# A change to a kernel

A Trainium2 kernel in Tile. Each change is traced through the code before it is run; then its result is given, and at the end why.

## The inputs

From the reference program:

~~~python
D_MODEL = 1024
BATCH = 1
SEQ = 256
DEPTH = 2
HEAD_DIM = 64
N_SB = 6
N_DSA = 6
N_IDX = 8
IDX_DIM = 64
TOPK_MAX = 256
N_HG = 4
HG_DK = 128
HG_DV = 64
D_FF = 4 * D_MODEL
ROPE_THETA = 500000.0
ROT_DIM = HEAD_DIM // 4
Q_BLOCK = 128
HG_CHUNK = 64
EPS = 1e-6
F_MIN = 1e-12
NEG = -1e30
W_SB = N_SB * HEAD_DIM
W_DSA = N_DSA * HEAD_DIM
W_HF = N_HG * HG_DK
W_HV = N_HG * HG_DV
IDX_SCALE = (IDX_DIM * N_IDX) ** -0.5
SPLITS = (W_SB, W_SB, W_SB,
          W_DSA, HEAD_DIM, HEAD_DIM,
          N_IDX * IDX_DIM, IDX_DIM, N_IDX,
          W_HF, W_HF, W_HV, W_HV,
          D_MODEL, D_MODEL, D_MODEL)
D_IN = sum(SPLITS)
DEPTH_2 = 1
MEM_LEN = 256
GRID_W = 64
NA_HEADS = D_MODEL // (2 * HEAD_DIM)
NA_WIN_ROWS = 8
NA_WIN_COLS = 16
DIL_PAIRS = ((128, 1), (512, 4), (2048, 16))
DIL_GROUPS = len(DIL_PAIRS)
DIL_HEADS_PER_GROUP = D_MODEL // (4 * HEAD_DIM)
DIL_HEADS = DIL_GROUPS * DIL_HEADS_PER_GROUP
DIL_BLOCK = 128
MEM_HEADS = 4
T5_BUCKETS = 32
T5_MAX_DIST = 1024
def setup_inputs(seed=0):
    out = dict(first_inputs(seed))
    for name, value in second_inputs(seed + 1).items():
        if name != "x":
            out[name + "_2"] = value
    return out
def setup_inputs(seed=0):
    import zlib
    import numpy as np
    out = dict(_drawn_inputs(seed))
    spreads = {}
    factors = {'norm_mix': 3.234,
     'qn_dsa': 5.829,
     'kn_dsa': 6.961,
     'hgrn_lb': 3.562,
     'hgrn_onorm': 4.469,
     'g_mix_2': 8.0,
     'qk_gain_2': 4.251,
     't5_table_2': 4.041,
     'g_mem_2': 8.0,
     'b_r1_2': 64.0,
     'b_r2_2': 34.768,
     'na_rpb_2': 4.558,
     'g_ffn_2': 8.0}
    for name, (base, spread) in spreads.items():
        noise = np.random.default_rng([zlib.crc32(name.encode()), seed]).standard_normal(out[name].shape)
        drawn = base * np.exp(spread * noise) if base else spread * noise
        out[name] = jnp.asarray(drawn.astype(out[name].dtype))
    for name, factor in factors.items():
        out[name] = (out[name] * factor).astype(out[name].dtype)
    return out
~~~

## The kernel

This version passes the check below. Parts that the changes do not touch are left out, as marked.

~~~python
import math
from contextlib import ExitStack
import numpy as np
import concourse.bass as bass
import concourse.tile as tile
from concourse import mybir
from concourse._compat import with_exitstack
F32 = mybir.dt.float32
F32R = mybir.dt.float32r
BF16 = mybir.dt.bfloat16
U8 = mybir.dt.uint8
U32 = mybir.dt.uint32
# ... lines 13 to 17 left out
T = 256
D = 1024
# ... lines 20 to 26 left out
NE = 32
# ... lines 28 to 40 left out
C_MIX, C_MLP, C_MIX2, C_FFN2, C_MEM, C_LB, C_ON, C_QK, N_COLS = 0, 16, 32, 40, 48, 56, 64, 66, 72
R_QN, R_KN, R_BR, N_ROWS = 0, 128, 256, 292
def _constants():
    i = np.arange(128)
    c = {}
    c["ident"] = np.eye(128)
    c["suffix"] = i[:, None] >= i[None, :]
    c["ones"] = np.ones((128, 128))
    c["before"] = i[:, None] < i[None, :]
    c["sbneg"] = np.where(i[:, None] < i[None, :], 0.0, NEG)
    c["causneg"] = np.where(i[None, :] <= i[:, None], 0.0, NEG)
    mats, sels = [], []
    for h in LEVELS:
        m = np.zeros((128, 128))
        for p in range(128):
            r = p // (2 * h) * 2 * h + h - 1
            if p > r:
# ... lines 58 to 72 left out
    at, o = {}, 0
    order = [k for k in c if k not in LATE] + list(LATE)
    for k in order:
        at[k] = (o, c[k].shape[1])
        o += c[k].shape[1]
    return at, np.concatenate([np.asarray(c[k], np.float32) for k in order], axis=1)
LATE = ("lev", "sel", "suffix")
CONST_AT, CONSTS = _constants()
N_KEEP = CONST_AT["lev"][0]
class Core:
    def __init__(self, tc, ctx, a, ring=4):
        self.tc, self.nc, self.a, self.ctx = tc, tc.nc, a, ctx
        nc = self.nc
        self.const = ctx.enter_context(tc.tile_pool(name="const", bufs=1))
        self.tiny = ctx.enter_context(tc.tile_pool(name="tiny", bufs=6))
        self.ring = ctx.enter_context(tc.tile_pool(name="ring", bufs=ring))
        self.dram = ctx.enter_context(tc.tile_pool(name="dram", bufs=1, space=bass.MemoryType.DRAM))
        self.psum = ctx.enter_context(tc.tile_pool(name="psum", bufs=8, space=PSUM))
        self.cst = self.const.tile([128, N_KEEP], F32, name="cst")
        self.cols = self.const.tile([128, N_COLS], F32, name="cols")
        self.rows = self.const.tile([128, N_ROWS], F32, name="rows")
        self.half = self.const.tile([128, 16], F32, name="half")
        nc.gpsimd.memset(self.half, -0.5)
        self.x = self.const.tile([128, 2, D], F32, name="x")
        self.tasks, self.of_table, self.set = [], [], None
    def open_dense(self, low, high):
        pool = lambda ctx, name, bufs, **side: ctx.enter_context(
            self.tc.tile_pool(name=name, bufs=bufs, reuse_waits="tile", **side))
        self.p8 = pool(self.ctx, "p8", 3, side="right")
        self.split_p = pool(low, "split", 4, side="right")
        self.xt = pool(self.ctx, "xt", 1)
        self.p4 = pool(self.ctx, "p4", 8)
        self.p2 = pool(high, "p2", 10)
# ... lines 106 to 112 stand in the diff
    def t4(self, name, dt=F32):
        return self.p4.tile([128, 1024], dt, tag="s4", name=name)
    def t2(self, name, dt=F32):
        return self.p2.tile([128, 512], dt, tag="s2", name=name)
    def load_consts(self):
        nc = self.nc
        x = self.a["x"].rearrange("(t p) d -> p t d", p=128)
        for t in range(2):
            nc.sync.dma_start(self.x[:, t], x[:, t])
        nc.sync.dma_start(self.cst[:, :128], self.a["consts"][:, :128])
        nc.sync.dma_start(self.cols, self.a["cols"])
    def load_later(self):
        nc, pin = self.nc, self.tc.keep_in_program_order
        pin(nc.gpsimd.dma_start(self.rows, self.a["rows"].to_broadcast([128, N_ROWS])))
        pin(nc.gpsimd.dma_start(self.cst[:, 128:], self.a["consts"][:, 128:N_KEEP]))
    def start(self, gen, rate=1):
        self.tasks.append([gen, rate, 0])
    def step(self):
        for task in list(self.tasks):
            task[2] += task[1]
            while task[2] >= 1:
                task[2] -= 1
# ... lines 135 to 137 left out
    def until(self, reached):
        while not reached():
            assert self.tasks
            self.step()
    def run(self, chunks):
        for _ in self.stream(chunks):
            self.step()
        self.until(lambda: not self.tasks)
    def c(self, name):
        o, n = CONST_AT[name]
        return self.cst[:, o:o + n]
    def ps(self, name="ps"):
        return self.psum.tile([128, 512], F32, tag="ps", name=name)
    def load(self, src, kt, n):
        w = self.ring.tile([128, 2048], F32, tag="w", name="w")
        v = w[:, :kt * n].rearrange("p (k n) -> p k n", n=n)
        if len(src.shape) == 2:
            self.nc.sync.dma_start(v, src.rearrange("(k p) n -> p k n", p=128))
        else:
            for g in range(src.shape[1]):
                m = src.shape[2]
                self.nc.sync.dma_start(v[:, :, g * m:g * m + m], src[:, g].rearrange("(k p) n -> p k n", p=128))
        return v
    def split(self, v):
        nc, k, n = self.nc, v.shape[1], v.shape[2]
# ... lines 163 to 169 left out
    def split_rows(self, v):
        k = v.shape[1]
# ... lines 172 to 184 left out
    def stream(chunks):
        cur = None
        for nxt in chunks:
# ... lines 188 to 193 left out
    def mark(act):
        yield
        act()
    def proj_rows(self, src, n, xs, kt, done, by_tile=False):
# ... lines 198 to 201 left out
        def chunk(k0, k1):
            w, cut = self.split_rows(src() if callable(src) else self.load(src[k0 * 128:k1 * 128], k1 - k0, n))
# ... lines 204 to 219 left out
    def proj_cols(self, src, n, xs, kt, done, early=None):
# ... lines 221 to 227 left out
        def chunk(i):
            blocks = min(per, nb - i)
            v = self.load(src[:, i * 128:(i + blocks) * 128], kt, blocks * 128)
# ... lines 231 to 252 left out
    def rstd(self, out, ms):
        nc = self.nc
        self.tc.keep_in_program_order(nc.gpsimd.tensor_scalar(out, ms, EPS, None, op0=ALU.add))
# ... lines 256 to 263 left out
    def norm(self, gain):
        nc = self.nc
        parts, ready = [], set()
        def task(t):
# ... lines 268 to 272 left out
            ms, rs = self.small(1, "ms"), self.small(1, "rs")
# ... lines 274 to 299 left out
    def late_norm(self, gain, rows=None, parts=None):
        nc = self.nc
        parts, ready = parts or [], []
        rows = rows or [self.x[:, t] for t in range(2)]
# ... lines 304 to 322 left out
        def factor(t, rs=None):
            junk = self.t4("junk")
            ms, rs = self.small(1, "ms"), rs or self.small(1, "rs")
            nc.scalar.activation(junk, rows[t], AF.Square, scale=1.0 / 32, accum_out=ms)
            self.rstd(rs, ms)
            return rs
# ... lines 329 to 331 left out
    def to_parts(self, hi, lo, ps, gain=None):
        if gain is None:
            self.nc.scalar.activation(hi, ps, AF.Copy)
            self.nc.vector.tensor_sub(lo, ps, hi)
        else:
            self.nc.scalar.activation(hi, ps, AF.Identity, scale=gain)
            self.nc.vector.scalar_tensor_tensor(lo, ps, gain, hi, op0=ALU.mult, op1=ALU.subtract)
    def add_x(self, t, c0, ps, factor=None):
        x = self.x[:, t, c0:c0 + ps.shape[1]]
        if factor is None:
            self.nc.vector.tensor_add(x, x, ps)
        else:
            self.nc.vector.scalar_tensor_tensor(x, ps, factor, x, op0=ALU.mult, op1=ALU.add)
    def heads_T(self, out, nb, get, wait=0, order=None, gain=None):
        nc = self.nc
        copy = dict(func=AF.Copy) if gain is None else dict(func=AF.Identity, scale=gain)
        for _ in range(wait):
            yield
        for b0 in range(0, nb, 2):
            m = min(2, nb - b0)
            ps = self.ps().rearrange("p (m t) -> p m t", m=2)
            for b in range(m):
                for t in range(2):
                    ins = nc.tensor.transpose(ps[:, b, t * 128:t * 128 + 128], get(t, b0 + b), self.c("ident"))
                    if b0 == b == t == 0:
                        self.tc.keep_in_program_order(ins)
            for b in range(m):
                o = order and order[b0 + b]
                if o:
                    nc.scalar.activation(out[:, b0 + b].rearrange(o[1], **o[2]), ps[:, b].rearrange(o[0], **o[2]), **copy)
                elif order:
                    nc.scalar.activation(out[:, b0 + b], ps[:, b], **copy)
            if not order:
                nc.scalar.activation(out[:, b0:b0 + m], ps[:, :m], **copy)
            yield
    def softmax(self, lg, raw=None):
        nc, m = self.nc, lg.shape[1]
        mx, sm, rc = self.small(m, "mx"), self.small(m, "sm"), self.small(m, "rc")
        src, scale = (lg, 1.0) if raw is None else (raw, 0.125)
        nc.vector.tensor_reduce(mx, src, axis=AX.X, op=ALU.max, negate=True)
        if raw is not None:
            nc.vector.tensor_scalar(mx, mx, scale, None, op0=ALU.mult)
        for j in range(m):
            self.act(lg[:, j], src[:, j], AF.Exp, bias=mx[:, j:j + 1], scale=scale, accum_out=sm[:, j:j + 1])
        yield
        nc.vector.reciprocal(rc, sm)
        for j in range(m):
            nc.vector.tensor_scalar(lg[:, j], lg[:, j], rc[:, j:j + 1], None, op0=ALU.mult)
        yield
    def table(self, name):
# ... lines 382 to 384 left out
        load = self.nc.scalar.preload_act_table_set if isinstance(name, str) else self.nc.scalar.preload_act_table
        ins = self.tc.keep_in_program_order(load(name))
        for of in self.of_table:
# ... lines 388 to 401 left out
class Memory:
    def __init__(self, core, km, vm):
        self.k, self.nc, self.km, self.vm = core, core.nc, km, vm
    def load(self):
        k, a = self.k, self.k.a
        self.rows = [k.t4("mem") for _ in range(2)]
        for t in range(2):
            self.nc.scalar.dma_start(self.rows[t], a["mem"][t * 128:t * 128 + 128])
    def norm(self):
        k = self.k
        parts = [k.blocks(k.t8(n, F32R).rearrange("p (k t) -> p k t", t=T)) for n in ("memh", "meml")]
        self.xs = k.late_norm(C_MEM, self.rows, parts)
# ... lines 414 to 418 left out
        self.rs = [k.tiny.tile([128, 1], F32, tag="rs_mem", name="rs_mem", bufs=2) for _ in range(2)]
        for t in range(2):
            self.xs.factor(t, self.rs[t])
    def project(self):
        k, nc, a = self.k, self.nc, self.k.a
        raw = {}
        def done(t, ps):
# ... lines 426 to 428 left out
            nc.scalar.activation(x, ps[:, :256], AF.Copy, scale=self.rs[t])
            nc.scalar.activation(sq, x, AF.Square, scale=0.125)
            nc.scalar.activation(self.vm[:, t], ps[:, 256:], AF.Copy, scale=self.rs[t])
            ms, rs = k.small(4, "ms"), k.small(4, "rs")
            nc.vector.tensor_reduce(ms, sq.rearrange("p (h n) -> p h n", n=64), axis=AX.X, op=ALU.add)
            k.rstd(rs, ms)
            xh = x.rearrange("p (h n) -> p h n", n=64)
            nc.vector.tensor_mul(xh, xh, rs[:, :, None].to_broadcast([128, 4, 64]))
            if t:
                k.start(k.heads_T(self.km, 2, lambda t, b: raw["k"][:, 0, t, b * 128:b * 128 + 128], WAIT_X["km"],
                                  gain=k.cols[:, C_QK + 5:C_QK + 6]))
        return k.proj_rows(a["w_mem_kv_2"], 512, lambda t=None, k=8: self.xs(t), 8, done)
class First:
    def __init__(self, core, ctx):
        self.k, self.nc, tc = core, core.nc, core.tc
        self.t8, self.t4, self.t2 = core.t8, core.t4, core.t2
        self.once = ctx.enter_context(tc.tile_pool(name="once", bufs=1))
        self.oT = ctx.enter_context(tc.tile_pool(name="oT", bufs=1))
    def load(self):
        self.raw = []
        for name in ("lev", "sel", "suffix"):
            o, n = CONST_AT[name]
            for i in range(o, o + n, 512):
                self.raw.append(self.t2("raw")[:, :min(512, o + n - i)])
                self.k.tc.keep_in_program_order(
                    self.nc.gpsimd.dma_start(self.raw[-1], self.k.a["consts"][:, i:i + self.raw[-1].shape[1]]))
    def prepare(self):
        k, nc = self.k, self.nc
        self.lev = self.once.tile([128, 1536], F32R, name="lev")
        self.sel = self.once.tile([128, 192], U8, name="sel")
        self.sums = self.once.tile([128, 2, 128], F32R, name="sums")
# ... lines 460 to 464 left out
        e = self.once.tile([128, 4, 4], F32, name="e_lb")
        self.lb = self.once.tile([128, 2, 4], F32, name="lb")
        self.oml = self.once.tile([128, 2, 4], F32, name="oml")
# ... lines 468 to 478 left out
        nc.vector.tensor_scalar(self.oml, self.lb, -1.0, 1.0, op0=ALU.mult, op1=ALU.add)
    def hgrn_project(self, l, w, xs):
        k, nc = self.k, self.nc
        st = {}
        def tile(name):
            if name not in st:
                st[name] = self.t4(name).rearrange("p (h t) -> p h t", h=4)
            return st[name]
# ... lines 487 to 490 left out
        def f_done(i, ps):
            f = self.t2("sf").rearrange("p (h t) -> p h t", h=2)
            k.sigmoid(f, ps)
            for j in range(2):
                h = i + j
                nc.vector.tensor_scalar(f[:, j], f[:, j], self.oml[:, l, h:h + 1], self.lb[:, l, h:h + 1],
                                        op0=ALU.mult, op1=ALU.add)
            nc.vector.tensor_scalar(tile("hk")[:, i:i + 2], f, -1.0, 1.0, op0=ALU.mult, op1=ALU.add)
# ... lines 499 to 509 left out
        return ([k.mark(lambda: k.table(AF.Sigmoid))] + k.proj_rows(w[:, 3272:3784], 512, xs, 8, v_done)
                + k.proj_cols(w[:, 2760:3272], 512, xs, 8, f_done)
                + k.proj_cols(w[:, 2248:2760], 512, xs, 8, q_done) + [k.mark(begin)])
    def hgrn(self, l, st):
# ... lines 514 to 544 left out
        def scale(t, lev):
# ... lines 546 to 550 left out
            for half, src in ((0, hk), (1, hq)):
                zz = z[:, :, j].rearrange("p h (b u w) -> p h b u w", u=2, w=hw)[:, :, :, half]
                ss = src[:, :, tok].rearrange("p h (b u w) -> p h b u w", u=2, w=hw)[:, :, :, half]
                if half == 0 and lev < 2:
                    k.tc.keep_in_program_order(nc.gpsimd.tensor_mul(zz, zz, ss))
# ... lines 556 to 588 left out
        order = [(t, lev) for t in range(2) for lev in range(8)]
# ... lines 590 to 597 left out
        for i, (t, lev) in enumerate(order):
            ps = products(t, lev)
            if i + 4 < 16:
                nxt = order[i // 4 * 4 + 4]
# ... lines 602 to 608 left out
            if i + 2 < 16:
                scale(*order[i + 2])
# ... lines 611 to 629 left out
        ms, rs = k.small(8, "ms"), k.small(8, "rs")
        nc.vector.tensor_reduce(ms, sq.rearrange("p t h n -> p (t h) n"), axis=AX.X, op=ALU.add)
        k.rstd(rs, ms)
        yield
        og = o.rearrange("p t h n -> p (t h) n")
        nc.vector.tensor_mul(og, og, rs[:, :, None].to_broadcast([128, 8, 64]))
# ... lines 636 to 642 left out
        for m in range(2):
            for t in range(2):
                ins = nc.tensor.transpose(ps[:, m, t * 128:t * 128 + 128], ot[:, t, m * 128:m * 128 + 128], k.c("ident"))
                if m == t == 0:
                    k.tc.keep_in_program_order(ins)
        k.to_parts(hi, lo, ps, k.cols[:, C_ON + l:C_ON + l + 1])
        self.out["hg"] = k.blocks(hi), k.blocks(lo)
    def rope(self, x, n, t):
# ... lines 651 to 655 left out
        wide = lambda v: v[:, None, :].to_broadcast([128, n, v.shape[1]])
# ... lines 657 to 660 left out
    def dsa_project(self, l, w, xs):
        k, nc = self.k, self.nc
        st = {}
        def qk_done(i):
            def done(t, ps):
                if i == 0 and t == 0:
                    st["qk"] = self.t4("qk").rearrange("p (t h n) -> p t h n", t=2, h=8)
                    st["dv"] = self.once.tile([128, 2, 64], F32, name="dv")
# ... lines 669 to 677 left out
                nc.vector.tensor_reduce(st["ms", t][:, h[0]:h[1]], sq, axis=AX.X, op=ALU.add)
                if i:
                    nc.scalar.activation(st["dv"][:, t], ps[:, 192:], AF.Copy)
                    st["rs", t] = k.small(7, "rs")
                    k.rstd(st["rs", t], st["ms", t])
            return done
        def i1_done(t, ps):
            if t == 0:
                st["iqk"] = [self.t4(f"iqk{t}") for t in range(2)]
                st["iw"] = self.once.tile([128, 2, 8], F32, name="iw")
            nc.scalar.activation(st["iqk"][t][:, :292], ps, AF.Copy)
        def i2_done(t, ps):
            x = st["iqk"][t]
            nc.scalar.activation(x[:, 292:576], ps[:, :284], AF.Copy)
            nc.vector.tensor_scalar(st["iw"][:, t], ps[:, 284:292], IDX_SCALE, None, op0=ALU.mult)
# ... lines 693 to 700 left out
    def dsa(self, l, st):
# ... lines 702 to 704 left out
            yield
        iqT = self.once.tile([128, 5, T], F32, name="iqT")
        yield from k.heads_T(iqT, 5, lambda t, b: st["iqk"][t][:, b * 128:b * 128 + 128])
        dqT = self.t4("dqT").rearrange("p (b t) -> p b t", t=T)
        for t in range(2):
            x = qk[:, t, :7]
            k.tc.keep_in_program_order(nc.vector.tensor_mul(x, x, st["rs", t][:, :, None].to_broadcast([128, 7, 64])))
            for h0, h1, r in ((0, 6, R_QN), (6, 7, R_KN)):
                gain = k.rows[:, r + l * 64:r + l * 64 + 64]
                nc.vector.tensor_mul(x[:, h0:h1], x[:, h0:h1], gain[:, None, :].to_broadcast([128, h1 - h0, 64]))
            self.rope(x, 7, t)
            nc.gpsimd.tensor_copy(qk[:, t, 7], qk[:, t, 6])
        score = [self.t2("score").rearrange("p (a n) -> p a n", a=2) for _ in range(2)]
        last = None
        def add(j, pss):
            for t, ps in enumerate(pss):
                acc, work = (score[t][:, i, :ps.shape[1]] for i in range(2))
                if j == 0:
                    nc.vector.tensor_scalar(acc, ps, 0.0, iw[:, t, :1], op0=ALU.max, op1=ALU.mult)
                else:
                    nc.scalar.activation(work, ps, AF.Relu)
                    nc.vector.scalar_tensor_tensor(acc, work, iw[:, t, j:j + 1], acc, op0=ALU.mult, op1=ALU.add)
        for j in range(8):
# ... lines 728 to 734 left out
            if last:
                add(*last)
            last = j, pss
            yield
        add(*last)
# ... lines 740 to 751 left out
        for t in range(2):
            acc, work = (score[t][:, i, :128 * t + 128] for i in range(2))
            nc.vector.tensor_scalar(work, acc, GONE, None, op0=ALU.is_equal)
            nc.vector.tensor_scalar(work, work, 1.0, -NEG, op0=ALU.subtract, op1=ALU.mult)
# ... lines 756 to 758 left out
        while "hg" not in self.out:
# ... lines 760 to 762 left out
        for t, pairs in ((0, (0, 1, 2)), (1, (0, 1)), (1, (2,))):
# ... lines 764 to 772 left out
            for odd in range(2):
                lg = self.t2("lg")[:, :m * n].rearrange("p (m n) -> p m n", m=m)
                nc.vector.scalar_tensor_tensor(lg, ps[odd], 0.125, bias[t][:, None, :].to_broadcast([128, m, n]),
                                               op0=ALU.mult, op1=ALU.add)
                lgs.append(lg)
                rest.append(k.softmax(lg))
# ... lines 779 to 841 left out
                nc.vector.tensor_add(zd[:, 0::2], pd[:, 0::2], k.c("sbneg")[:, None, :].to_broadcast([128, 2, 128]))
# ... lines 843 to 875 left out
    def mixer(self, l, xs, then):
# ... lines 877 to 901 left out
                    mix["tiles"] = hi, lo
                hi, lo = (v[i // 4][:, i % 4:i % 4 + 2] for v in mix["tiles"])
# ... lines 904 to 919 left out
        chunks = self.dsa_project(l, w, xs)
# ... lines 921 to 934 left out
    def mlp(self, l, xs, then, by_tile):
        k, nc, a = self.k, self.nc, self.k.a
        acc, square = [], []
        def factors():
            for t in range(2):
                rs = xs.factor(t)
# ... lines 941 to 979 left out
        chunks, downs = [], []
# ... lines 981 to 985 left out
class Second:
    def __init__(self, core, ctx):
        self.k, self.nc, tc = core, core.nc, core.tc
        pool = lambda name, bufs: ctx.enter_context(tc.tile_pool(name=name, bufs=bufs, reuse_waits="tile"))
        self.once = pool("once2", 1)
# ... lines 991 to 1006 left out
    def heads(self, src, n, xs, gain, out, name, by_tile=False, order=None):
# ... lines 1008 to 1010 left out
        def done(t, ps):
# ... lines 1012 to 1019 left out
            ms, rs = k.small(m, "ms"), k.small(m, "rs")
# ... lines 1021 to 1025 left out
        def task():
            for _ in range(WAIT_X[name[:2] + name[2:] * (name[0] == "q" and name[1] == "a")]):
                yield
            yield from k.heads_T(out(), n // 128, lambda t, b: st["x"][t][:, b * 128:b * 128 + 128], order=order,
                                 gain=k.cols[:, C_QK + gain:C_QK + gain + 1])
# ... lines 1031 to 1053 left out
    def pair(self, b, qT, kT, v, logits, out):
# ... lines 1055 to 1061 left out
        for odd in range(2):
            lg = k.t2("lg").rearrange("p (t n) -> p t n", t=2)
# ... lines 1064 to 1084 left out
    def near_pair(self, b, q, kk, v, bias, out):
# ... lines 1086 to 1095 left out
        lg = k.t2("lg").rearrange("p (m n) -> p m n", m=4)
# ... lines 1097 to 1119 left out
    def chunks(self, xs, memory, load_ahead, before_last, then):
# ... lines 1121 to 1124 left out
        def once(name, make):
# ... lines 1126 to 1130 left out
        blocks = lambda name, n: once(name, lambda: k.t4(name)[:, :n * T].rearrange("p (n t) -> p n t", n=n))
        qa, ka = blocks("qa", 4), blocks("ka", 4)
        va = once("va", lambda: [k.t2("va") for _ in range(2)])
        vw = once("vw", lambda: k.t8("vw").rearrange("p (w n) -> p w n", w=4))
        qm = once("qm", lambda: k.t2("qm").rearrange("p (n t) -> p n t", n=2))
        qd = [blocks("qd0", 3), once("qd1", lambda: self.once.tile([128, 3, T], F32, name="qd1"))]
        kd = [blocks("kd0", 3), once("kd1", lambda: self.once.tile([128, 4, T], F32, tag="km", name="kd1")[:, :3])]
        vd = [once(f"vd{b}", lambda: k.t4("vd")[:, :768].rearrange("p (t n) -> p t n", t=2)) for b in range(2)]
        mix = once("mix", lambda: [k.t8("mix", F32R).rearrange("p (s k t) -> p s k t", s=2, t=T) for _ in range(2)])
# ... lines 1140 to 1144 left out
        def na(first):
# ... lines 1146 to 1153 left out
            done.add(f"na{first}")
            if {"na0", "na1"} <= done:
                done.add("na")
                load_ahead(["s8"])
        def mem():
            out = mix()[1]
            yield from self.wait("qm")
            for b in range(2):
                yield from self.pair(b, qm(), self.km, self.vm, lambda h, ps, lg: ps, (out[:, 0, 2 + b], out[:, 1, 2 + b]))
            done.add("mem")
        def dilated(b, t):
# ... lines 1165 to 1180 left out
            for odd in range(2):
                lg = self.lgd.tile([128, 1, 384], F32, tag="lgd", name="lgd")
                nc.vector.scalar_tensor_tensor(lg[:, 0, :T], p[odd][:, :T], 0.125, far[i][:, odd], op0=ALU.mult, op1=ALU.add)
                nc.vector.scalar_tensor_tensor(lg[:, 0, T:].rearrange("p (g n) -> p g n", g=2),
                                               p[odd][:, T:].rearrange("p (g n) -> p g n", g=2), 0.125,
                                               self.far4[:, 2 * b + odd::4], op0=ALU.mult, op1=ALU.add)
                rest.append(k.softmax(lg))
                next(rest[odd])
                lgs.append(lg.rearrange("p m (g n) -> p (m g) n", n=128))
# ... lines 1190 to 1210 left out
            done.add(f"dil{b}{t}")
        def factors():
            self.rs = [self.once.tile([128, 1], F32, name=f"rs_x{t}") for t in range(2)]
            for t in range(2):
                xs.factor(t, self.rs[t])
        def windows(t):
            if t == 0:
                made["rows"] = k.dram.tile([T, 512], F32, name="va_rows")
            rows, pin = made["rows"], k.tc.keep_in_program_order
            pin(nc.gpsimd.dma_start(rows[t * 128:t * 128 + 128], va()[t]))
            if t:
                for i, c in enumerate(WINDOWS):
                    pin(nc.gpsimd.dma_start(vw()[:, i], rows.rearrange("(r c) n -> r c n", r=4)[:, c:c + 32]))
        def rests(b, t):
            v, pin = vd[b](), k.tc.keep_in_program_order
            if t == 0:
                made["rests", b] = k.dram.tile([2, T, 128], F32, name=f"vd_rows{b}")
            rows = made["rests", b]
            pin(nc.gpsimd.dma_start(rows[:, t * 128:t * 128 + 128].rearrange("g p n -> p g n"),
                                    v[:, t, 128:].rearrange("p (g n) -> p g n", g=2)))
            if t:
                for g in range(2):
                    pin(nc.gpsimd.dma_start(v[g * 64:g * 64 + 64, :, 128:], rows[g].rearrange("(j t c) n -> j t (c n)", t=2, c=2)))
        def first_ahead():
            vd[1]()
            k.until(lambda: {"na", "mem"} <= done)
# ... lines 1237 to 1243 stand in the diff
        chunks += self.values(w[:, 1024:1536], 512, xs, lambda t: va()[t], then=windows)
        chunks += self.heads(w[:, 512:1024], 512, xs, 1, ka, "ka") + start(na(0), NA_RATE) + start(na(1), NA_RATE)
        chunks += self.heads(w[:, 3840:4096], 256, xs, 4, qm, "qm") + start(mem(), MEM_RATE)
        for b in range(2):
            cols = lambda o: w[:, o:o + 768].rearrange("r (g b n) -> r g b n", g=3, b=2)[:, :, b]
            chunks += self.heads(cols(1536), 384, xs, 2, qd[b], f"qd{b}", order=[BY_REST] * 3)
            keys = self.heads(cols(2304), 384, xs, 3, kd[b], f"kd{b}", order=[None, BY_REST, BY_REST])
            if b:
                keys.insert(1, k.mark(first_ahead))
            chunks += keys + start(dilated(b, 0), DIL_RATE) + start(dilated(b, 1), DIL_RATE)
            chunks += self.values(cols(3072), 384, xs, lambda t, b=b: vd[b]()[:, t], f"vd{b}", then=lambda t, b=b: rests(b, t))
        def rows(k0):
            return lambda t=None, k=8: [Core.blocks(mix()[k0 // 4][:, i]) for i in range(2)]
        def out():
            k.until(lambda: "na" in done)
            load_ahead(["xh", "xl"])
            w_out[4, 1] = load_out(4, 512)
            load_ahead(["w", "w"])
# ... lines 1262 to 1264 left out
        def load_out(i, j):
            return k.load(a["w_out_2"][i * 128:i * 128 + 512, j:j + 512], 4, 512)
        def load(k0, c):
            if not w_out:
                for i, j in ((0, 0), (0, 512), (4, 0)):
                    w_out[i, j // 512] = load_out(i, j)
            return w_out[k0, c]
        w_out = {}
        for k0 in (0, 4):
            chunks.append(k.mark(last if k0 else out))
            for c in range(2):
                def add(t, ps, c=c, k0=k0):
# ... lines 1277 to 1279 left out
                chunks += k.proj_rows(lambda k0=k0, c=c: load(k0, c), 512, rows(k0), 4, add, by_tile=k0 == 4)
        return chunks
class Experts:
    def __init__(self, core):
        self.k, self.nc = core, core.nc
        self.order = []
        self.pools = {"xh": core.xt, "xl": core.xt, "s4": core.p4, "s8": core.p8, "w": core.ring}
        self.loads, self.ready, self.turn = 0, [], 0
        self.logits, self.steps = {}, 0
    def load_router(self, low):
        k, nc = self.k, self.nc
        self.low = low
        self.pools["extra"] = k.extra
        self.w_r = self.pool(low, "router", 1).tile([128, 8, 36], F32, name="w_r")
        k.tc.keep_in_program_order(nc.gpsimd.dma_start(self.w_r, k.a["w_r"].rearrange("(k p) n -> p k n", p=128)))
        for i in range(8):
            nc.gpsimd.tensor_scalar(self.w_r[:, i], self.w_r[:, i], k.cols[:, C_FFN2 + i:C_FFN2 + i + 1], None, op0=ALU.mult)
    def before_last(self, high):
        self.pools["wa"], self.pools["wb"] = (self.pool(high, name, n) for name, n in (("ring_a", 3), ("ring_b", 2)))
        self.tT = self.pools["wa"].tile([128, 2048], F32, tag="wa", name="tT").rearrange("p (k t) -> p k t", t=T)
        self.ms = self.k.tiny.tile([128, 2, 2], F32, tag="ms_x", name="ms_x", bufs=1)
        self.load(["wb", "w", "s4", "s8", "wb", "wa", "wa", "w"])
    def pool(self, ctx, name, bufs):
        side = "right" if ctx is self.low else "left"
        return ctx.enter_context(self.k.tc.tile_pool(name=name, bufs=bufs, reuse_waits="tile", side=side))
    def one(self, shape, name, dt=F32):
        return self.small.tile(shape, dt, name=name)
    def place(self, tag, name, dt=F32):
        n = 2 if tag == "s4" else 1
        return [self.pools[tag].tile([128, 2048 // n], dt, tag=tag, name=name).rearrange("p (k n) -> p k n", n=512) for _ in range(n)]
    def load(self, places=()):
        self.order += places
        while len(self.ready) < len(self.order) and self.loads < 6 * NE:
            e, i = divmod(self.loads, 6)
            views = self.place(self.order[self.loads % len(self.order)], "we")
            self.loads += 1
            w = self.k.a["experts"][e, i].rearrange("p (k n) -> p k n", n=512)
            for j, v in enumerate(views):
                n = v.shape[1]
                w_j, left = w[:, j * n:j * n + n], 6 * NE - self.loads
                if left == 0:
                    cuts = [(v[:, :, c:c + 256], w_j[:, :, c:c + 256]) for c in (0, 256)]
                else:
                    m = 1 if left == 2 else 2 if left in (3, 4, 5) else n
                    cuts = [(v[:, r:r + m], w_j[:, r:r + m]) for r in range(0, n, m)]
                for to, of in cuts:
                    self.k.tc.keep_in_program_order(self.nc.sync.dma_start(to, of))
            self.ready.append([v[:, j] for v in views for j in range(v.shape[1])])
    def piece(self):
        return self.ready.pop(0)
    def start(self, t, c):
        k, x = self.k, self.k.x[:, t, 512 * c:512 * c + 512]
        k.tc.keep_in_program_order(self.nc.scalar.activation(k.ps("junk"), x, AF.Square, scale=1.0 / 32,
                                                             accum_out=self.ms[:, c, t:t + 1]))
        k.start(self.columns(t, c))
    def columns(self, t, c):
        k, nc, pin = self.k, self.nc, self.k.tc.keep_in_program_order
# ... lines 1337 to 1340 left out
        for m in range(4):
            pin(nc.tensor.transpose(ps[:, m], k.x[:, t, (4 * c + m) * 128:(4 * c + m + 1) * 128], k.c("ident")))
        pin(nc.scalar.activation(self.tT[:, 4 * c:4 * c + 4, tok], ps, AF.Copy))
        yield
        if c == 0:
            self.logits[t] = k.ps("lg_ps")[:, :36]
        for m in range(4 * c, 4 * c + 4):
            pin(nc.tensor.matmul(self.logits[t], self.tT[:, m, tok], self.w_r[:, m], start=m == 0, stop=m == 7))
        self.steps += 1
    def route(self):
        k, nc = self.k, self.nc
        v = nc.vector
        wide = lambda ap, n: ap.to_broadcast([128, 2, n])
        k.until(lambda: self.steps == 4)
        self.small = self.pool(self.low, "route3", 1)
        self.lg = self.one([128, 2, 49], "lg")
        self.group, self.best = self.one([128, 2, 8], "group"), self.one([128, 2, 8], "best")
        for b in (self.lg, self.group, self.best):
            nc.gpsimd.memset(b, BIG)
        self.xs_p = self.pool(self.low, "xs3", 2)
        self.y_p = self.pool(self.low, "y3", 1)
        self.work = self.pool(self.low, "work3", 2)
        self.pools["wc"] = self.pool(self.low, "ring_c", 2)
        self.load(["s8", "wa", "wc", "wc"])
        rs2 = self.one([128, 2], "rs")
        v.tensor_add(rs2, self.ms[:, 0], self.ms[:, 1])
        k.rstd(rs2, rs2)
        rs = self.rs = [rs2[:, t:t + 1] for t in range(2)]
        lg, group, best = self.lg, self.group, self.best
        fine = lg[:, :, 11:43]
        for t in range(2):
            v.scalar_tensor_tensor(lg[:, t, 7:43], self.logits[t], rs[t], k.rows[:, R_BR:R_BR + 36], op0=ALU.mult, op1=ALU.add)
        v.tensor_reduce(group[:, :, 0], lg[:, :, 7:11], axis=AX.X, op=ALU.max)
        mg = self.one([128, 2, 11], "mg")
        for t in range(2):
            v.match_replace(mg[:, t], group[:, t], lg[:, t, :11], GONE)
        other = self.one([128, 2, 4], "other")
        v.tensor_scalar(other, mg[:, :, 7:], GONE, NEG, op0=ALU.not_equal, op1=ALU.mult)
        f4 = fine.rearrange("p t (g e) -> p t g e", g=4)
        v.tensor_add(f4, f4, other[:, :, :, None].to_broadcast([128, 2, 4, 8]))
        m8, mf = self.one([128, 2, 8], "m8"), self.one([128, 2, 38], "mf")
        for t in range(2):
            v.max(m8[:, t], fine[:, t])
        v.tensor_copy(best[:, :, :2], m8[:, :, :2])
        for t in range(2):
            v.match_replace(mf[:, t], best[:, t], lg[:, t, 11:], GONE)
        A = self.one([128, 2, NE], "A")
        v.tensor_scalar(A, mf[:, :, :NE], GONE, None, op0=ALU.is_equal)
        pp = [k.ps()[:, :NE] for _ in range(2)]
        nc.tensor.matmul(pp[0], k.c("before"), A[:, 0], start=True, stop=True)
        nc.tensor.matmul(pp[1], k.c("ones"), A[:, 0], start=True, stop=False)
        nc.tensor.matmul(pp[1], k.c("before"), A[:, 1], start=False, stop=True)
        place = self.place_of = self.one([128, 2, NE], "place")
        for t in range(2):
            v.scalar_tensor_tensor(place[:, t], pp[t], 1.0, A[:, t], op0=ALU.add, op1=ALU.mult)
        self.gathering = self.gather(0)
        self.first = next(self.gathering)
        low = self.one([128, 2, 2], "low")
        v.tensor_scalar(low[:, :, 0], group[:, :, 0], -1.0, None, op0=ALU.mult)
        v.tensor_scalar(low[:, :, 1], m8[:, :, 0], -1.0, None, op0=ALU.mult)
        E, G = self.one([128, 2, NE], "E"), self.one([128, 2, NE], "G")
        gs, den = self.one([128, 2], "gs"), self.one([128, 2], "den")
        for t in range(2):
            k.act(mg[:, t, 7:], lg[:, t, 7:11], AF.Exp, bias=low[:, t, :1], accum_out=gs[:, t:t + 1])
            k.act(E[:, t], fine[:, t], AF.Exp, bias=low[:, t, 1:])
        v.tensor_mul(G, A, E)
        v.tensor_reduce(den, G, axis=AX.X, op=ALU.add)
        v.tensor_mul(den, den, gs)
        v.reciprocal(den, den)
        v.tensor_mul(G, G, wide(den[:, :, None], NE))
        self.G = G
    def gather(self, q):
        k, nc, v = self.k, self.nc, self.nc.vector
        S = self.work.tile([128, 2, 4 * CAP], F32, tag="S", name="S")
        for t in range(2):
            s = S[:, t].rearrange("p (e c) -> p e c", c=CAP)
            v.tensor_tensor(s, k.c("ranks")[:, None, :].to_broadcast([128, 4, CAP]),
                            self.place_of[:, t, 4 * q:4 * q + 4, None].to_broadcast([128, 4, CAP]), op=ALU.is_equal)
            v.tensor_scalar(S[:, t], S[:, t], self.rs[t], None, op0=ALU.mult)
        xs = self.xs_p.tile([128, 8, 4 * CAP], F32, tag="xs", name="xs")
        for k0 in (0, 4):
# ... lines 1422 to 1426 left out
            for i in range(4):
                g = k.cols[:, C_FFN2 + k0 + i:C_FFN2 + k0 + i + 1]
                if i % 2:
                    v.tensor_scalar(xs[:, k0 + i], ps[:, i], g, None, op0=ALU.mult)
# ... lines 1431 to 1433 left out
    def gates(self, S, q):
        k, nc, v = self.k, self.nc, self.nc.vector
        sg = self.work.tile([128, 2, 4 * CAP], F32, tag="sg", name="sg", bufs=1)
        for t in range(2):
            v.scalar_tensor_tensor(sg[:, t].rearrange("p (e c) -> p e c", c=CAP), S[:, t].rearrange("p (e c) -> p e c", c=CAP),
                                   0.0, self.G[:, t, 4 * q:4 * q + 4, None].to_broadcast([128, 4, CAP]),
                                   op0=ALU.is_gt, op1=ALU.mult)
        last = q == NE // 4 - 1
# ... lines 1442 to 1458 left out
    def overflow(self):
# ... lines 1460 to 1466 left out
        top = self.one([128, 1], "top")
        nc.vector.tensor_reduce(top[:1], ps[:1, :128], axis=AX.X, op=ALU.max)
        count = self.one([128, 1], "count", I32)
        nc.vector.tensor_copy(count[:1], top[:1])
        late = self.one([128, 2, NE], "late")
        nc.vector.tensor_scalar(late, self.place_of, float(LIMIT), None, op0=ALU.is_gt)
        nc.vector.tensor_mul(late, late, self.G)
        (wa,), (wb,), (tT,) = (self.place(tag, n) for tag, n in (("wa", "wa"), ("s8", "wb"), ("wa", "tT")))
        tT = tT.rearrange("p k n -> p (k n)").rearrange("p (k t) -> p k t", t=T)
        ga = self.y_p.tile([128, D], F32, tag="y4", name="ga")
        g, gT = ga[:, :512], ga[:, 512:]
        most_tokens = nc.values_load(count[:1], min_val=0, max_val=T)
        with tc.If(most_tokens > LIMIT):
            for t in range(2):
                for c in range(2):
                    for m in range(4):
                        nc.tensor.transpose(ps[:, m * 128:m * 128 + 128], k.x[:, t, (4 * c + m) * 128:(4 * c + m + 1) * 128], k.c("ident"))
                    nc.vector.tensor_copy(tT[:, 4 * c:4 * c + 4, t * 128:t * 128 + 128], ps.rearrange("p (m t) -> p m t", m=4))
            with tc.For_i(0, NE, 1) as e:
                for t in range(2):
                    tok = slice(t * 128, t * 128 + 128)
                    for k0 in (0, 4):
                        for i, w in enumerate((wa, wb)):
                            nc.sync.dma_start(w, piece(e, 2 * i + k0 // 4))
                            for kk in range(4):
                                gain = k.cols[:, C_FFN2 + k0 + kk:C_FFN2 + k0 + kk + 1]
                                nc.vector.tensor_scalar(w[:, kk], w[:, kk], gain, None, op0=ALU.mult)
                                nc.tensor.matmul(hs[i], tT[:, k0 + kk, tok], w[:, kk], start=k0 + kk == 0, stop=k0 + kk == 7)
                    nc.scalar.activation(g, hs[0], AF.Silu, scale=self.rs[t])
                    nc.vector.scalar_tensor_tensor(g, hs[1], self.rs[t], g, op0=ALU.mult, op1=ALU.mult)
# ... lines 1497 to 1499 left out
                    for c, w in enumerate((wa, wb)):
# ... lines 1501 to 1504 left out
                        nc.vector.scalar_tensor_tensor(x, yp, late[:, t, bass.ds(e, 1)], x, op0=ALU.mult, op1=ALU.add)
    def run(self, out):
# ... lines 1507 to 1509 left out
        y4, nxt = None, self.first
        for e in range(NE):
# ... lines 1512 to 1515 left out
            if i in (1, 2) and e + 4 < NE:
# ... lines 1517 to 1519 left out
            last = e == NE - 1
# ... lines 1521 to 1537 left out
            else:
                nc.vector.scalar_tensor_tensor(g, g, gate[:, i:i + 1], hp[:, 1], op0=ALU.mult, op1=ALU.mult)
# ... lines 1540 to 1543 left out
            if i == 0 and gate is None:
                y4 = [self.y_p.tile([128, D], F32, tag="y4", name="y4")]
            def copy_y(yp, js, cs):
                ys = [v[i * 32:i * 32 + 32].rearrange("p (c j n) -> p c j n", c=2, j=4) for v in y4]
# ... lines 1548 to 1555 left out
            def sum_up(c):
                for t in range(2):
                    for n, v in enumerate(y4):
                        ins = nc.tensor.matmul(acc[t][c], sgT[:, t * 128:t * 128 + 128], v[:, c * 512:c * 512 + 512],
                                               start=e == 3, stop=last and n == 1)
                        if last:
                            k.tc.keep_in_program_order(ins)
# ... lines 1563 to 1577 left out
                        copy_y(yp[:, None], js, slice(c, c + 1))
                for c in range(2):
                    sum_up(c)
            else:
                yp = k.ps("yp")[:, :256].rearrange("p (c n) -> p c n", c=2)
                for c in range(2):
                    products(self.piece(), yp[:, c], range(4))
                if gate is not None and i == 0:
                    y4 = [v[:, n:n + 2].rearrange("p k n -> p (k n)")
                          for v in self.place(self.order[6 * NE % len(self.order)], "y4", F32R) for n in range(0, v.shape[1], 2)]
                copy_y(yp, range(4), slice(0, 2))
            self.load()
            if i == 3 and not last:
                for c in range(2):
                    sum_up(c)
def _biases(rpb, t5):
    out = np.full((9, 128, 512), NEG, np.float32)
    col = np.arange(64)
# ... lines 1596 to 1598 left out
    at = np.clip(keys - col[:, None] + 15, 0, 30)
# ... lines 1600 to 1620 left out
def _prepare(i):
# ... lines 1622 to 1627 left out
    a["rows"] = np.concatenate(
# ... lines 1629 to 1635 left out
    pieces = np.empty((NE, 6, 128, 4, 512), np.float32)
    for j, n in enumerate(("w1_2", "w3_2")):
        pieces[:, 2 * j:2 * j + 2] = f(n)[0].reshape(NE, 2, 4, 128, 512).transpose(0, 1, 3, 2, 4)
    pieces[:, 4:] = f("w2_2")[0].reshape(NE, 4, 128, 2, 512).transpose(0, 3, 2, 1, 4)
    a["experts"] = pieces.reshape(NE, 6, 128, 2048)
# ... lines 1641 to 1644 left out
def tile_kernel(ctx: ExitStack, tc: tile.TileContext, a, out):
    core = Core(tc, ctx, a)
    core.load_consts()
    low, high, part = ExitStack(), ExitStack(), ExitStack()
    core.open_dense(low, high)
# ... lines 1650 to 1662 left out
    def chunks():
# ... lines 1664 to 1666 left out
        for layer in range(2):
            yield from first.mixer(layer, norms[2 * layer], norms[2 * layer + 1])
            if layer:
                yield core.mark(second_block)
            mlp = first.mlp(layer, norms[2 * layer + 1], norms[2 * layer + 2], not layer)
            if layer:
                mlp.insert(M_AT[2], core.mark(lambda: experts.load_router(low)))
                mlp.insert(M_AT[1], core.mark(lambda: memory[0].norm()))
                mlp.insert(M_AT[0], core.mark(lambda: memory[0].load()))
            yield from mlp
        yield from second[0].chunks(norms[4], memory[0].project(), experts.load, moe, experts.start)
    core.run(chunks())
    low.close()
    experts.route()
    experts.run(out)
    high.close()
    low.close()
def kernel(**inputs):
# ... lines 1685 to 1691 stand in the diff
        tile_kernel(tc, aps, out)
    r = bass_utils.run_bass_kernel_spmd(nc, [arrays], core_ids=[0])
    return r.results[0]["out"].reshape(1, T, D)
~~~

## The check

Each version is built for the chip and then run in the instruction-level simulator with its race detector on. The run must end, and the outputs must be finite and agree with the reference within bounds. A version can fail by a data race, a semaphore race, a deadlock, NaN or inf, wrong values, a read of memory that it has not written, or a refusal by the build. The simulator fills memory that was never written with NaN and refuses most reads of bytes that still belong to an earlier tile. Tile gives a tile its slot at its first write; tiles of one tag take their slots in the order in which the code first writes them, while other ready work may be reordered; a deadlock over slots is found when the kernel is built.

## Change 1, to the kernel above

~~~diff
--- before.py
+++ after.py
@@ -106,7 +106,7 @@
         self.new_pool = pool
     def open_extra(self, high):
         high.close()
-        self.extra = self.new_pool(self.ctx, "extra", 1)
+        self.extra = self.new_pool(self.ctx, "extra", 2)
         self.p2 = self.new_pool(high, "p2", 10)
     def t8(self, name, dt=F32):
         return self.p8.tile([128, 2048], dt, tag="s8", name=name)
@@ -1237,7 +1237,7 @@
             load_ahead(["s4", "s4", "s4"])
         start = lambda gen, rate=1: [k.mark(lambda: k.start(gen, rate))]
         chunks = [k.mark(factors)] + list(memory)
-        chunks.insert(1, k.mark(lambda: load_ahead(["extra"])))
+        chunks.insert(1, k.mark(lambda: load_ahead(["extra", "extra"])))
         for i in range(2):
             chunks += self.heads(w[:, i * 256:i * 256 + 256], 256, xs, 0, lambda i=i: qa()[:, 2 * i:2 * i + 2], f"qa{i}", by_tile=i == 0,
                                  order=[BY_WINDOW] * 2)
@@ -1685,7 +1685,7 @@
     import concourse.bacc as bacc
     from concourse import bass_utils
     arrays = _prepare(inputs)
-    nc = bacc.Bacc("TRN2", target_bir_lowering=False, num_devices=1)
+    nc = bacc.Bacc("TRN2", target_bir_lowering=False, num_devices=1, dynamic_dma_scratch_size=1024)
     aps = {n: nc.dram_tensor(n, v.shape, mybir.dt.from_np(v.dtype), kind="ExternalInput").ap() for n, v in arrays.items()}
     out = nc.dram_tensor("out", (T, D), F32, kind="ExternalOutput").ap()
     with tile.TileContext(nc) as tc:
~~~

### Trace

1. Hunks in order.
   - `open_extra`: pool "extra" goes from 1 to 2 slots.
   - `chunks`: `load_ahead(["extra"])` becomes `["extra", "extra"]`, so `Experts.order` gains one entry at the front.
   - `bacc.Bacc(...)`: `dynamic_dma_scratch_size=1024`, which touches the SBUF carveout for descriptors of DMAs issued on gpsimd.

2. Space. `place` gives "extra" a tile of `[128, 2048 // n]` F32 with n = 1, which is 8192 bytes per partition. The Trainium skill's SBUF page puts the default scratch at 16 KiB per partition. If the argument counts the same bytes, 16384 - 1024 = 15360 bytes come back against 8192 taken, a net gain of 7168 bytes. The pool is opened on the left stack through `self.ctx`; later `p2` starts 8 KiB higher while the limit moves by 15 KiB. The space question closes.

3. Does the number of order entries per tag still equal the slots? Printed entries:
   - extra 2
   - s8 1 (`na`)
   - s4 3 (`first_ahead`)
   - xh, xl, w, w
   - wb, w, s4, s8, wb, wa, wa, w (`before_last`)
   - s8, wa, wc, wc (`route`)

   Totals are extra 2, s8 3, s4 4 entries (8 half tiles, pool of 8), xh and xl 1 each, w 4, wb 2, wa 3, wc 2. The sum is 22, formerly 21. Every count matches its pool, so no rotation asks for an extra slot.

4. Does the data follow the views? `divmod(self.loads, 6)` selects expert and piece independently of the tag, and `ready.append`/`ready.pop(0)` keep FIFO order. Loads 0 and 1 are expert 0, pieces 0 and 1, in the two extra slots. Load 22 reuses the slot of load 0; it is issued after `piece()` has popped that piece and its readers are written. Load 191 has `left == 0` and is cut by columns as before. Values do not move.

5. The modulus also feeds `self.place(self.order[6 * NE % len(self.order)], "y4", F32R)`. Formerly 192 % 21 = 3, an s4 entry. Now 192 % 22 = 16. Indices: 0-1 extra, 2 s8, 3-5 s4, 6 xh, 7 xl, 8-9 w, 10 wb, 11 w, 12 s4, 13 s8, 14 wb, 15-16 wa, 17 w, 18 s8, 19 wa, 20-21 wc. Entry 16 is wa: one tile, `v.shape[1]` = 4, so `range(0, 4, 2)` still yields two y4 views of 1024 columns. The shape closes.

6. Can that wa tile get a slot? At e=28 the loads issued are 168 + 22 = 190. The wa loads so far have index mod 22 in {15, 16, 19}: 181, 182 and 185, all of expert 30. So y4, first written by `copy_y` for e=28, must wait for piece 181, read by the first products of e=30. Formerly s4 loads 170-172 belonged to expert 28 and were already consumed. Is this a cycle? The e=30 first products need piece 181, loaded already, the xs of the last group, and a PSUM slot. They do not read y4.

7. PSUM count in that wait: four `acc` tiles, yp of e=28 and yp of e=29 make 6 of 8, leaving two for hp and the transpose of e=30. Once 181 is read its slot frees, y4 is written, and both yp tiles drain. Load 191 (index 15, wa) comes after y4 in tag order and waits for 182, again expert 30, while it serves expert 31. No cycle follows from the printed lines; it costs overlap. The pins in the left-out part of `run` cannot be tested; the printed pins on `sum_up` apply only when `last`.

8. The scratch at 1024. A descriptor is 16 bytes, and the DMA page places the tx and rx rings in 16 partitions each. One reading gives 1024 / 16 = 64 entries per engine and side. The largest printed gpsimd transfer is `w_r`, `"(k p) n -> p k n"`: 128 × 8 = 1024 runs of 144 bytes, 64 per engine, plus one completion descriptor. `windows` makes 4 × 32 = 128 runs of 2 KiB, 32 per engine if k = 4; `rests` makes 256 runs, 16 per engine. `rows` and the constants make 128 runs each.

9. So `w_r` stands at the edge: 64 data entries fit, while 65 in one transfer do not if the completion entry occupies the same ring. The hang page names too many descriptors for the carveout as a cause of hangs. The Trainium skill does not say how the scratch size maps to ring entries or whether a full ring is drained while being filled. This stays open as a risk, not a shown failure.

10. Ordering: the second extra tile is an ordinary pool tile written by a sync DMA and read by matmuls, so Tile orders it. The early load needs only the pool opened by `open_extra` and `self.pools["extra"] = k.extra`, set in `load_router` during the second mlp, before `Second.chunks`.

11. Weighing: space, rotation, data and shapes close. The y4 move to wa waits on expert 30 but closes no cycle, because its first products read no y4 and PSUM has two slots left. The riskiest new access is the `w_r` DMA through the small scratch, followed by the y4 slot. A pass is narrowly forecast, with a hang or a builder refusal as the alternatives.

Verdict before the run: it passes the check (chance of passing: 56 in 100).

### Result

The version deadlocked.

~~~text
DeadlockException: Deadlock detected!
Tile tT_16134 (needed by I-16150, BassTileConditionalBlock from kernel.py::1479) is waiting for a slot of tag 'wa' of pool 'ring_a' (bufs=3); only 2 of that tag's slots are held (by we_15873, y4_15862), but this control-flow block can't start until as many are free as its body uses.
If the tiles on a line above must be live at the same time, raise bufs= for their tag or give some of them another tag.
  line 1691, in kernel: with tile.TileContext(nc) as tc:
~~~

## Trying a fix

The message puts y4_15862 and we_15873 in two of ring_a's three slots. `overflow` places both `wa` and `tT` under tag "wa", so its block needs two free slots and finds one. The second "extra" entry makes `order` 22 long. Then 192 % 22 = 16 puts y4 in wa, and load 191, index 15, is wa too; with 21 entries both were s4. Wa loads 169, 170 and 173 belong to expert 28, but y4 and piece 191 are likely still needed after the block. A repair can leave the block only one wa tile. Both wc slots last hold loads 174 and 175 of expert 29, so `tT` fits there, with the same shape. The s8 slots hold only load 189 of expert 31, so `wb` can stay.

~~~diff
--- before.py
+++ after.py
@@ -1472,5 +1472,5 @@
         nc.vector.tensor_scalar(late, self.place_of, float(LIMIT), None, op0=ALU.is_gt)
         nc.vector.tensor_mul(late, late, self.G)
-        (wa,), (wb,), (tT,) = (self.place(tag, n) for tag, n in (("wa", "wa"), ("s8", "wb"), ("wa", "tT")))
+        (wa,), (wb,), (tT,) = (self.place(tag, n) for tag, n in (("wa", "wa"), ("s8", "wb"), ("wc", "tT")))
         tT = tT.rearrange("p k n -> p (k n)").rearrange("p (k t) -> p k t", t=T)
         ga = self.y_p.tile([128, D], F32, tag="y4", name="ga")
~~~

The block then asks for one wa slot, one wc slot and one s8 slot. Beside y4 and load 191 one wa slot is free, and both wc slots should be free once expert 29 is done. No pool grows, so the space total is unchanged. The place of the `overflow` call is left out, and the 1024-byte scratch under the `w_r` DMA was never reached by a run; a fault hidden there is the main doubt, yet a pass is likelier. Chance of passing: 77 in 100.

The patched version was refused by the build.

~~~text
ValueError: DMA of tensor w_r_9266 needs 1024 descriptors, 65 per DMA engine including its semaphore entry when spread over all 16 engines; the Pool's descriptor ring holds 62 data descriptors plus one semaphore entry per engine, so at most 992 data descriptors in all. One descriptor moves the last dimension of the access pattern, a run of 36 element(s) of 4 bytes, and the other dimensions repeat it 1024 times in total (access pattern [[288, 128], [36, 8], [1, 36]]). Split this dma_start into several smaller ones (along the last dimension for a long row, along the first for many rows).
  line 1691, in kernel: with tile.TileContext(nc) as tc:
~~~

### A second try, on top of the first

The deadlock no longer shows, and the build now stops at a second fault that it may have hidden: step 9 named this edge. The `w_r` DMA repeats a run of 36 elements 128 × 8 = 1024 times. Over 16 engines that is 64 data descriptors, and 65 with the semaphore entry. The ring holds 62 + 1. That matches 1024 / 16 = 64 entries less one, so `dynamic_dma_scratch_size=1024` set it off. A repair that keeps `w_r` one gpsimd DMA of these 1024 runs has to supply 64 data entries. At 2048 bytes the same arithmetic gives 128 entries, or 126 data descriptors. The printed `windows` and `rests` DMAs need at most 32 per engine. A larger scratch, unlike a split of `w_r`, also gives room to gpsimd DMAs in left-out lines, and still pays for the second extra slot.

~~~diff
--- before.py
+++ after.py
@@ -1686,5 +1686,5 @@
     from concourse import bass_utils
     arrays = _prepare(inputs)
-    nc = bacc.Bacc("TRN2", target_bir_lowering=False, num_devices=1, dynamic_dma_scratch_size=1024)
+    nc = bacc.Bacc("TRN2", target_bir_lowering=False, num_devices=1, dynamic_dma_scratch_size=2048)
     aps = {n: nc.dram_tensor(n, v.shape, mybir.dt.from_np(v.dtype), kind="ExternalInput").ap() for n, v in arrays.items()}
     out = nc.dram_tensor("out", (T, D), F32, kind="ExternalOutput").ap()
~~~

The `w_r` transfer needs 65 entries per engine, and the ring should now offer 127. The scratch gives back 16384 - 2048 = 14336 bytes per partition against 8192 for the second extra slot, so 6144 bytes remain over. The wc slot for `tT` stays as patched. Left-out gpsimd transfers or a wait in the left-out tail of `run` could still fail, but every printed count closes, so a pass is likely. Chance of passing: 87 in 100.

The patched version passed the check.

The run confirms that both refusals are gone; the patched version was not run on a chip. The patch cures both faults: the block needs one `wa` slot instead of two, and the ring has room for the `w_r` transfer. It gives up 1024 of the bytes saved on scratch; the second extra slot stays. Splitting the `w_r` DMA is another place to mend. The call of `overflow` stands in left-out lines, so that the block comes before the last readers of `y4` and load 191 is inferred from the message and from the patch's effect.

## Why change 1 failed

The message itself gives the rule that decides the first case: where a control-flow block first writes its tiles of a tag, as here, it cannot start until as many of that tag's slots are free as its body uses. Before the change `y4` took index 3 (`s4`), and the last `wa` loads were 182, 183 and 186, only 186 of them a piece of expert 31, so the fixed names in `overflow` found their slots.

The second message gives the other rule: one transfer's descriptors on an engine, with its semaphore entry, must fit the Pool's ring. The default scratch had kept that ring long enough for `w_r`.

On a chip. The build stops while the instructions are being ordered, so no program exists and nothing reaches a chip.

The trace in hindsight. No step visited `for tag, n in (("wa", "wa"), ("s8", "wb"), ("wa", "tT"))` in `overflow`. Step 5 moved `y4` to `wa` and closed on shape; step 3 counted the order entries alone against the slots and concluded that "no rotation asks for an extra slot". Adding `y4`, load 191 and the two block tiles gives four for three slots, which would have raised the suspicion before the run.

Step 6 is also wrong: 181 mod 22 is 5, not 15, so `y4` does not wait for a piece of expert 30. Step 7 builds on it: load 191 does not wait for 182. The search for a cycle went to the wrong tiles, and step 11 repeated it.

Step 8 counted the descriptors of `w_r` rightly. Step 9 took it that 64 data entries fit and left the matter as a risk; the ring holds 62.

To carry over. When a change alters the length of a rotation whose modulus also picks the slot of another tile, recompute that pick and the last loads. Then, for each tag that a control-flow block uses, add the tiles that still hold slots when the block must start to the slots that its body uses for other tiles, and compare the sum with bufs. When a change shrinks the descriptor scratch, count the descriptors per engine of the gpsimd transfer that needs the most, its semaphore entry included, and leave a margin where the ring's exact capacity is not known.
